# A change to a kernel

A Trainium2 kernel in raw Bass for eight cores. Each change is traced through the code before it is run; then its result is given, and at the end why.

## The inputs

From the reference program:

~~~python
D_MODEL = 1024
BATCH = 1
SEQ = 2048
DEPTH = 1
CHUNK = 64
EPS = 1e-6
HG_WIDTH = D_MODEL // 2
HG_DK = 128
HG_DV = 128
HG_HEADS = HG_WIDTH // HG_DK
RW_WIDTH = D_MODEL - HG_WIDTH
RW_HEAD = 64
RW_HEADS = RW_WIDTH // RW_HEAD
RW_DECAY_LORA = 64
RW_A_LORA = 64
RW_GATE_LORA = 128
RW_GN_EPS = 64e-5
HG_COLS = 4 * HG_WIDTH
RW_COLS = 3 * RW_WIDTH + RW_DECAY_LORA + RW_A_LORA + RW_GATE_LORA
IN_COLS = HG_COLS + RW_COLS
D_FF = ((8 * D_MODEL // 3 + 255) // 256) * 256
kernel_name = 'hymba_hgrn2_rwkv7_hybrid_block'
_drawn_inputs = setup_inputs
def setup_inputs(seed: int = 0) -> dict:
    key = jax.random.key(seed)
    ks = jax.random.split(key, 24)
    f32 = jnp.float32
    nrm = lambda k, shape, s: jax.random.normal(k, shape, f32) * s
    return {
        'x': jax.random.normal(ks[0], (BATCH, SEQ, D_MODEL), f32),
        'norm1_w': 1.0 + nrm(ks[1], (DEPTH, D_MODEL), 0.05),
        'w_in': nrm(ks[2], (DEPTH, D_MODEL, IN_COLS), D_MODEL ** -0.5),
        'hg_lower_bounds': nrm(ks[3], (DEPTH + 1, HG_WIDTH), 0.1),
        'hg_norm_w': 1.0 + nrm(ks[4], (DEPTH, HG_WIDTH), 0.05),
        'rw_mix': jax.random.uniform(ks[5], (DEPTH, RW_COLS), f32),
        'rw_w0': jax.random.uniform(ks[6], (DEPTH, RW_WIDTH), f32, -5.0, -0.5),
        'rw_w2': nrm(ks[7], (DEPTH, RW_DECAY_LORA, RW_WIDTH), 0.1 * RW_DECAY_LORA ** -0.5),
        'rw_a0': nrm(ks[8], (DEPTH, RW_WIDTH), 0.5),
        'rw_a2': nrm(ks[9], (DEPTH, RW_A_LORA, RW_WIDTH), 0.5 * RW_A_LORA ** -0.5),
        'rw_g2': nrm(ks[10], (DEPTH, RW_GATE_LORA, RW_WIDTH), RW_GATE_LORA ** -0.5),
        'rw_k_k': 0.85 + nrm(ks[11], (DEPTH, RW_WIDTH), 0.05),
        'rw_k_a': 1.0 + nrm(ks[12], (DEPTH, RW_WIDTH), 0.05),
        'rw_r_k': nrm(ks[13], (DEPTH, RW_HEADS, RW_HEAD), 0.1),
        'rw_ln_w': 1.0 + nrm(ks[14], (DEPTH, RW_WIDTH), 0.05),
        'rw_ln_b': nrm(ks[15], (DEPTH, RW_WIDTH), 0.02),
        'w_out': nrm(ks[16], (DEPTH, D_MODEL, D_MODEL), D_MODEL ** -0.5),
        'norm2_w': 1.0 + nrm(ks[17], (DEPTH, D_MODEL), 0.05),
        'ffn_w1': nrm(ks[18], (DEPTH, D_MODEL, D_FF), D_MODEL ** -0.5),
        'ffn_w3': nrm(ks[19], (DEPTH, D_MODEL, D_FF), D_MODEL ** -0.5),
        'ffn_w2': nrm(ks[20], (DEPTH, D_FF, D_MODEL), D_FF ** -0.5),
        'final_norm_w': 1.0 + nrm(ks[21], (D_MODEL,), 0.05),
    }
def setup_inputs(seed=0):
    import zlib
    import numpy as np
    out = dict(_drawn_inputs(seed))
    spreads = {}
    factors = {'hg_lower_bounds': 8.0,
     'hg_norm_w': 2.844,
     'rw_w2': 8.0,
     'rw_k_k': 3.921,
     'rw_k_a': 2.761,
     'rw_ln_w': 3.086,
     'rw_ln_b': 7.759,
     'norm2_w': 2.686}
    for name, (base, spread) in spreads.items():
        noise = np.random.default_rng([zlib.crc32(name.encode()), seed]).standard_normal(out[name].shape)
        drawn = base * np.exp(spread * noise) if base else spread * noise
        out[name] = __import__('jax').numpy.asarray(drawn.astype(out[name].dtype))
    for name, factor in factors.items():
        out[name] = (out[name] * factor).astype(out[name].dtype)
    return out
~~~

## The kernel

This version passes the check below. Parts that the changes do not touch are left out, as marked.

~~~python
from contextlib import ExitStack
import concourse.bass as bass
from concourse import mybir
F32 = mybir.dt.float32
F32R = mybir.dt.float32r
I32 = mybir.dt.int32
ALU = mybir.AluOpType
ACT = mybir.ActivationFunctionType
AX = mybir.AxisListType
CORES = 8
P = 128
CHUNK = 64
BLOCK = 512
# ... lines 14 to 22 left out
class Stages:
    def __init__(self, sem, names, ahead=0):
        self.sem, self.names, self.ahead, self.next = sem, names.split(), ahead, 0
    def at(self, step, name):
        return (step + self.ahead) * len(self.names) + self.names.index(name) + 1
    def one(self, name):
        assert self.names[self.next] == name, (self.names[self.next], name)
        self.next = (self.next + 1) % len(self.names)
        return 1
# ... lines 32 to 34 left out
def split_hi(eng, hi, raw):
    return eng.activation(hi, raw, ACT.Copy)
def split_lo(eng, lo, raw, hi):
    return eng.tensor_tensor(lo, raw, hi.bitcast(F32), ALU.subtract)
# ... lines 39 to 44 left out
def preparation(nc, ctx, dims, consts, A):
    W, COL = dims["W"], dims["COL"]
    U = W // P
# ... lines 48 to 86 left out
    def vector_part(dve):
        dve.wait_ge(loaded, 16 * len(tables))
        made_step(dve, dve.tensor_scalar(cols("omm", 14), cols("mix", 14), -1.0, 1.0, ALU.mult, ALU.add))
        made_step(dve, dve.tensor_scalar(cols("omka"), cols("k_a"), -1.0, 1.0, ALU.mult, ALU.add))
# ... lines 91 to 95 left out
    def bounds_part(dve):
        dve.wait_ge(made_act, 1)
        made_step(dve, dve.tensor_tensor(cols("low1"), cols("low0"), cols("low1"), ALU.add))
        made_step(dve, dve.reciprocal(cols("low1"), cols("low1")))
        made_step(dve, dve.tensor_tensor(cols("lb"), cols("low0"), cols("low1"), ALU.mult))
        made_step(dve, dve.tensor_scalar(cols("oml"), cols("lb"), -1.0, 1.0, ALU.mult, ALU.add))
# ... lines 102 to 148 left out
def recur(nc, dims, consts, A, S, channels, rows):
    D, T, W, OWN, COL = dims["D"], dims["T"], dims["W"], dims["OWN"], dims["COL"]
# ... lines 151 to 159 left out
    UNITS = U = W // P
    H = W // 64
    RW0 = 4 * W
    LORA0 = RW0 + 3 * W
    LAST = NB - 1
    OWN0 = BLOCK - OWN
    SLOTS = 2
# ... lines 167 to 172 left out
    w_in = A["w_in"]
# ... lines 174 to 177 left out
    for b in range(NB):
        tile_used(b, "dwda", 0, LORA0)
        for p in range(UNITS):
            for kind, first in (("k", RW0 + W), ("v", RW0 + 2 * W), ("f", W), ("i", 2 * W)):
# ... lines 182 to 184 left out
    for p in range(UNITS):
        for kind, first in (("r", RW0), ("q", 0), ("g", 3 * W)):
# ... lines 187 to 192 left out
    def project_slots(s):
        b, p = s // UNITS, s % UNITS
        if s < STEPS:
            norm = "n0 d0 n1 d1 n2 d2 n3 d3 " if p == 0 else ""
            return ("first " + norm + "k0 k1 k2 k3 v0 v1 v2 v3 f0 f1 f2 f3 i0 i1 i2 i3").split()
# ... lines 198 to 219 left out
    with ExitStack() as ctx:
        def sb(name, shape, dt=F32):
            return ctx.enter_context(nc.sbuf_tensor("r_" + name, shape, dt))
        def sem(name):
            return ctx.enter_context(nc.semaphore("r_" + name))
        hT = rows.split
        raw = [rows.raw[:, i].rearrange("p (k c) -> p k c", k=KT) for i in range(SLOTS)]
        wt = [[sb(f"w_hi{i}", [P, KT, P], F32R), sb(f"w_lo{i}", [P, KT, P], F32R)] for i in range(SLOTS)]
# ... lines 228 to 235 stand in the diff
        m_own = sb("m_own", [P, OWN + 2])
        t = {k: sb("t_" + k, [P, BLOCK]) for k in "k e1 e2 cs dm dx qq ln kk kp ak".split()}
        to = {k: sb("own_" + k, [P, OWN]) for k in "r e s".split()}
# ... lines 239 to 244 stand in the diff
        bk_ch, v_ch, hg_ch = sb("bk_ch", [P, U, 2, P]), sb("v_ch", [P, U, P]), sb("hg_ch", [P, U, 2, P])
        bk = [sb(f"bk{i}", [P, 2, W]) for i in range(2)]
        uv = [sb(f"uv{i}", [P, 2, U, 2, 64]) for i in range(2)]
        sc = [sb(f"sc{i}", [P, 2, U, 64]) for i in range(2)]
        pf = [sb(f"pf{i}", [P, H, 64]) for i in range(2)]
        at = sb("at", [P, H, 64])
# ... lines 251 to 261 left out
        def was(buf, inner):
            return buf[:, :].rearrange(f"p (a b) -> p a b", b=inner)
        rho = [was(t["k"], P), was(t["e1"], P)]
        rk_ch = was(t["e2"], P)
# ... lines 266 to 272 stand in the diff
        oh = xt[:, :, :].rearrange("p (t k) c -> p t (k c)", k=D // BLOCK)
        bank = [ctx.enter_context(nc.psum_tensor(f"r_bank{i}", [P, 512], F32)) for i in range(8)]
        b4 = [b[:, :].rearrange("p (a b) -> p a b", a=4) for b in bank]
        b8 = [b[:, :].rearrange("p (a b) -> p a b", a=8) for b in bank]
        bp = [b[:, :].rearrange("p (a b c) -> p a b c", a=4, b=2) for b in bank]
        RU, NS, HK, RY, HO = 2, 3, 4, 5, 6
        SMALL = bank[7]
        ybank = [b8[g][:, 0:4] for g in range(2)]
        zbank = [b8[g][:, 4:8] for g in range(2)]
        half = [slice(g * U, (g + 1) * U) for g in range(2)]
        ROWS = [slice(0, 64), slice(64, 128)]
# ... lines 284 to 289 stand in the diff
        NADD = Stages(sem("norm_adds"), "a1 a2 a3 a", ahead=1)
# ... lines 291 to 298 stand in the diff
        RDVE = Stages(sem("rw_dve"), "k w1 cs dm dx a1 v mx kk alpha kappa beta", ahead=1)
        RPOOL = Stages(sem("rw_pool"), "ck cv sk sv t kp ak", ahead=1)
        HACT = Stages(sem("hg_act"), "ef nf sf lf qq ee dd i", ahead=1)
        HDVE = Stages(sem("hg_dve"), "f1 kf cs dm kt", ahead=1)
        GACT, GATE = Stages(sem("own_gate_act"), "mixg expg"), Stages(sem("own_gate_dve"), "pg g1 sdg")
        FACT, FPOOL = Stages(sem("own_factor_act"), "pp qq"), Stages(sem("own_factor_pool"), "kp")
# ... lines 305 to 320 left out
        BDVE = Stages(sem("b_dve"), "a0 m0 ha0 a1 m1 ha1", ahead=2)
# ... lines 322 to 347 left out
        (load_tables, make_constants, make_tables, make_bounds, make_exponentials), constants, tables_made = \
            preparation(nc, ctx, dims, consts, A)
        block = ctx.enter_context(nc.Block())
        @block.sync
        def _(sp):
            ahead = [0]
            def load_x(b):
                sp.wait_ge(NHI.sem, NHI.at(b - 1, "hi3"))
                sp.wait_ge(NLO.sem, NLO.at(b - 1, "lo3"))
                x_t = A["x_t"][:, b * BLOCK:(b + 1) * BLOCK].rearrange("(k p) t -> p k t", p=P)
# ... lines 358 to 386 left out
            def prefetch_slot(n, name):
                if name == "turn" and FIRST - 1 <= n < NT:
                    sp.wait_ge(WLO.sem, WLO.at(NW - 1, "w"))
                    rows.load(sp, A["w_out"], n - FIRST + 1, rows.raw)
            def project_slot(s, name):
# ... lines 392 to 396 left out
                if name == "k2" and p == 0 and b < LAST:
# ... lines 398 to 412 left out
            def load_a(n):
# ... lines 414 to 418 left out
                sp.dma_start(bk_ch[ROWS[1], :, :, :], rw[ROWS[1], :, 2:4]).then_inc(ldA, 16)
                for k in range(2):
                    sp.dma_start(bk_ch[ROWS[0], :, :, ROWS[1 - k]], rw[ROWS[0], :, 2:4, ROWS[k]]).then_inc(ldA, 16)
                sp.dma_start(v_ch[:, :, :], rw[:, :, 4]).then_inc(ldA, 16)
                if is_own(n):
# ... lines 424 to 429 left out
                    if n == FIRST:
                        sp.dma_start(g2[:, :], A["rw_g2"]).then_inc(loaded_o, 16)
                        for dst, src in ((lnw, A["rw_ln_w"]), (lnb, A["rw_ln_b"])):
# ... lines 433 to 446 left out
                if name == ("z32" if last_of_block or n + 2 == FIRST else "r1") and n + 2 < NT:
                    load_a(n + 2)
                if name == "n1" and 0 <= n + 1 < NT:
                    load_h(n + 1)
# ... lines 451 to 458 stand in the diff
                    if n >= -2 and n + 2 != FIRST:
                        mix_slot(n, name)
                    for q in ps:
                        project_slot(n + LEAD, q)
# ... lines 463 to 466 left out
        def _(pe):
            begin(pe, [NPE, RPE, APE, *GPE, BPE, OBPE])
            def mm(out, lhs, rhs, start=True, stop=True):
                return pe.matmul(out, lhs, rhs, start=start, stop=stop, skip_group_check=True)
            def A_turn(n):
# ... lines 472 to 474 left out
                for b, src, name in ((0, v_ch, "v"), (1, bk_ch[:, :, 0], "bk0")):
                    pe.wait_ge(GDVE[b].sem, GDVE[b].at(n - 1, "pfin"))
                    for u in range(U):
                        last = pe.transpose(b4[b][:, u], src[:, u], ident[:, :])
                    last.then_inc(APE.sem, APE.one(name))
            def A_turn1(n):
# ... lines 481 to 483 left out
                for u in range(U):
                    last = pe.transpose(b4[0][:, u], bk_ch[:, u, 1], ident[:, :])
                last.then_inc(APE.sem, APE.one("bk1"))
            def A_bonus(n):
                pe.wait_ge(AACT.sem, AACT.at(n, "bk0"))
                for u in range(U):
                    last = mm(bank[1][:, 2 * u:2 * u + 2], rk_ch[:, u], headsel[:, :])
                last.then_inc(OAPE.sem, OAPE.one("bonus"))
            def A_scores(n, s, c):
# ... lines 493 to 501 left out
                for u in range(U):
                    for par in range(2):
                        rows = slice(64 * par, 64 * par + 64)
                        for r in ROWS:
                            held = b4[0 if r == rows else 1]
                            last = mm(held[r, u, 0:64], bk_ch[rows, u, c, r], al[s][rows, u, t])
                            if is_own(n):
                                last = mm(held[r, u, 64:128], bk_ch[rows, u, c, r], rho[s][rows, u, t])
                last.then_inc(APE.sem, APE.one(f"sc{c}"))
            def A_y(n, l):
                i = LEVELS.index(l)
                pe.wait_ge(APOOL.sem, APOOL.at(n, f"b{l}"))
                for g in range(2):
# ... lines 515 to 518 left out
                    for u in range(U):
                        for r in ROWS:
                            last = mm(ybank[g][r, u], bl[(i + 1) % 2][r, g * U + u], ts[r, g * U + u])
                    last.then_inc(GPE[g].sem, GPE[g].one(f"y{l}"))
            def A_z(n, l):
                for g in range(2):
# ... lines 525 to 534 left out
                    for u in range(U):
                        for r in ROWS:
                            last = mm(zbank[g][r, u], turned[r, g * U + u], other[r, g * U + u])
                    last.then_inc(GPE[g].sem, GPE[g].one(f"z{l}"))
            def B_r(n, s, c):
# ... lines 540 to 547 left out
                for u in range(U):
                    for par in range(2):
                        mm(b8[RU][ROWS[1 - par], u], sc[s][ROWS[par], c, u], uv[s][ROWS[par], c, u, par], start=(u == 0), stop=False)
                pe.wait_ge(BDVE.sem, BDVE.at(n - 1 + c, f"m{1 - c}"))
                for u in range(U):
                    for par in range(2):
                        last = mm(b8[RU][ROWS[1 - par], u], al[s][ROWS[par], u, t], nst[ROWS[par], u], start=False)
                last.then_inc(BPE.sem, BPE.one(f"r{c}"))
                if is_own(n):
# ... lines 557 to 559 left out
                    for u in range(U):
                        for par in range(2):
                            mm(b8[RY][ROWS[1 - par], c * U + u], sc_own[s][ROWS[par], c, U + u], uv[s][ROWS[par], c, u, par],
                               start=(u == 0), stop=False)
                            last = mm(b8[RY][ROWS[1 - par], c * U + u], rho[s][ROWS[par], u, t], nst[ROWS[par], u],
                                      start=False, stop=False)
                    last.then_inc(OBPE.sem, OBPE.one(f"q{c}"))
            def B_u(n, s, c):
# ... lines 568 to 570 left out
                for u in range(U):
                    for r in ROWS:
                        last = mm(b8[RU][r, U + u], pf[s][r, c * U + u], rneg[r, c * U + u])
                last.then_inc(BPE.sem, BPE.one(f"u{c}"))
            def B_n(n, s, c):
# ... lines 576 to 580 left out
                for u in range(U):
                    for par in range(2):
                        last = mm(b8[NS][ROWS[par], u], bk[s][:, c, u * P + 64 * par:u * P + 64 * par + 64], uv[s][:, c, u, par])
                last.then_inc(BPE.sem, BPE.one(f"n{c}"))
            def B_y(n, s, c):
                for u in range(U):
                    for par in range(2):
                        last = mm(b8[RY][ROWS[1 - par], c * U + u], sc_own[s][ROWS[1 - par], c, u], uv[s][ROWS[1 - par], c, u, par],
                                  start=False)
                last.then_inc(OBPE.sem, OBPE.one(f"y{c}"))
            def H_scores(n):
                pe.wait_ge(OBDVE.sem, OBDVE.at(o(n) - 1, "on"))
                for u in range(U):
                    last = mm(b4[HO][:, u], hg_ch[:, u, 0], hg_own[:, u, 0])
                last.then_inc(OBPE.sem, OBPE.one("hs"))
            def H_turn(src, b, s, name):
                for u in range(U):
                    last = pe.transpose(b4[b][:, u], src[:, u], ident[:, :])
                last.then_inc(s.sem, s.one(name))
            def H_o(n):
# ... lines 601 to 603 left out
                for u in range(U):
                    last = mm(b4[HO][:, u], hsc[:, u], itok[:, u], start=(u == 0), stop=False)
                last.then_inc(OBPE.sem, OBPE.one("ho"))
            def H_u(n, c):
# ... lines 608 to 612 left out
                for u in range(U):
                    last = mm(b4[HK][:, u], ktok[rows, u], itok[rows, u])
                last.then_inc(BPE.sem, BPE.one(f"hu{c}"))
            def H_q(n, c):
                pe.wait_ge(BPOOL.sem, BPOOL.at(n - 1 + c, f"hm{1 - c}"))
                for u in range(U):
                    last = mm(b4[HO][64 * c:64 * c + 64, u], hg_own[:, u, 0, 64 * c:64 * c + 64], hst[:, u], start=False)
                last.then_inc(OBPE.sem, OBPE.one(f"o{c}"))
            def keep_warm(count):
                for _ in range(count):
                    mm(SMALL[:, 0:P], ones[:, :], ident[:, :])
            def bank_free(w):
# ... lines 625 to 627 left out
                if kind == "dwda":
                    pe.wait_ge(LDVE.sem, LDVE.at(b, "pa"))
# ... lines 630 to 643 left out
            def product(b, kind, u, part, parts, first=0):
# ... lines 645 to 652 left out
                for k in range(KT * part // parts, KT * (part + 1) // parts):
                    last = three_passes(pe, prod(w)[:, first:BLOCK], (wt[w % SLOTS][0][:, k], wt[w % SLOTS][1][:, k]),
                                        (hT[0][:, k, first:BLOCK], hT[1][:, k, first:BLOCK]), k == 0, k == KT - 1)
                if part == parts - 1:
                    last.then_inc(PROD.sem, PROD.one("w"))
            def norm_sums(b):
# ... lines 659 to 661 left out
                pe.matmul(SMALL[:, :], ones[:, :], sums[:, 0], start=True, stop=True).then_inc(NPE.sem, NPE.one("sum"))
            def project_slot(s, name):
                if s >= STEPS:
                    if name in own_names[:NW - W0]:
                        kind, p = (name, 0) if name == "dg" else (name[0], int(name[1]))
                        product(LAST, kind, p, 0, 1, OWN0 - 2 if kind in ("dg", "r") else OWN0)
                    return
                b, p = s // UNITS, s % UNITS
# ... lines 670 to 684 stand in the diff
                if name == "f0":
                    pe.wait_ge(RACT.sem, RACT.at(s, "ea"))
                    pe.wait_ge(RACT.sem, RACT.at(s, "sq"))
                    pe.matmul(SMALL[:, :], headsum[:, :], t["kk"][:, :], start=True, stop=True).then_inc(RPE.sem, RPE.one("ss"))
                if name[0] in "kvfi" and name != "first":
                    product(b, name[0], p, int(name[1]), 4)
            def mix_slot(n, name):
# ... lines 692 to 745 left out
                elif name == "y4" and full:
                    pe.wait_ge(loaded_o, 48)
                    pe.wait_ge(BACT.sem, BACT.at(n, "U11"))
                    mm(bank[RU][:, :], sdg, g2[:, :]).then_inc(OBPE.sem, OBPE.one("gate"))
                elif name == "z4" and full:
# ... lines 751 to 757 stand in the diff
                    if n >= -1:
                        mix_slot(n, name)
                    for q in ps:
                        project_slot(n + LEAD, q)
        @block.scalar
        def _(act):
            begin(act, [rows.HI, NHI, LACT, RACT, HACT, XACT, YACT, AACT, *GACTS, BACT, OBACT])
            act.preload_act_table_set(ONE_SET)
            ahead = [0]
            def copy(dst, src, s, name, scale=1.0):
                act.activation(dst, src, ACT.Copy, scale=scale).then_inc(s.sem, s.one(name))
# ... lines 769 to 776 left out
            def weights_up_to(w):
                while ahead[0] <= w:
# ... lines 779 to 782 left out
                    split_hi(act, wt[w_ % SLOTS][0][:, :, :], raw[w_ % SLOTS][:, :, :]).then_inc(WHI.sem, WHI.one("w"))
# ... lines 784 to 787 left out
                act.activation(e, e, ACT.Ln, bias=column(prm, COL["one"])).then_inc(s.sem, s.one(ln))
                act.wait_ge(s.sem, s.at(n, ln))
                exp(dst, e, s, stage, -1.0)
            def shifted(dst, src, mixcol, s, stage):
                act.activation(dst, src, ACT.Copy, scale=column(prm, mixcol)).then_inc(s.sem, s.one(stage))
# ... lines 793 to 800 left out
            def root(b):
                act.wait_ge(NPE.sem, NPE.at(b, "sum"))
                act.wait_ge(NSC.sem, NSC.at(b - 1, "x3"))
                act.activation(rstds[:, :], SMALL[:, :], ACT.Ln, scale=1.0 / D, bias=column(prm, COL["eps"]))\
# ... lines 805 to 807 left out
            def hi(b, j):
# ... lines 809 to 811 left out
                split_hi(act, hT[0][:, 2 * j:2 * j + 2, :], xt[:, 2 * j:2 * j + 2]).then_inc(NHI.sem, NHI.one(f"hi{j}"))
            def chunk_decays(unit, b, scale, s):
                at_ = slice(unit * NC + b * BC, unit * NC + (b + 1) * BC)
                exp(keepE[:, at_], t["cs"][:, CHUNK // 2::CHUNK], s, "ee", scale)
                exp(keepL[:, at_], t["dm"][:, CHUNK - 1::CHUNK], s, "dd", scale)
            def inputs(s):
# ... lines 818 to 822 left out
                act.activation(out["i"][:, :], prod(w)[:, :], ACT.Copy).then_inc(HACT.sem, HACT.one("i"))
# ... lines 824 to 849 left out
            def project_slot(s, name):
# ... lines 851 to 865 left out
                elif name == "k0" and p == 0:
# ... lines 867 to 870 left out
                    act.wait_ge(RPOOL.sem, RPOOL.at(s - 1, "sk"))
                    shifted(m["k"][:, 1:BLOCK + 1], prod(where[b, "dwda", 0])[:, :], COL["mix"] + 3 * UNITS, LACT, "mixa")
                elif name == "k1" and p == 0:
                    act.wait_ge(LDVE.sem, LDVE.at(b, "pa"))
# ... lines 875 to 881 stand in the diff
                    act.wait_ge(PROD.sem, PROD.at(where[b, "k", p], "w"))
                    act.wait_ge(RDVE.sem, RDVE.at(s - 1, "k"))
                    act.wait_ge(LDVE.sem, LDVE.at(b, "pa"))
                    act.wait_ge(RPOOL.sem, RPOOL.at(s - 1, "sk"))
                    act.wait_ge(LPOOL.sem, LPOOL.at(b, "sa"))
                    shifted(m["k"][:, 1:BLOCK + 1], prod(where[b, "k", p])[:, :], COL["mix"] + UNITS + p, RACT, "mk")
                elif name == "v1":
                    act.wait_ge(RPE.sem, RPE.at(s, "w"))
                    act.wait_ge(HDVE.sem, HDVE.at(s - 1, "kf"))
                    act.wait_ge(LDVE.sem, LDVE.at(b, "rec"))
                    exp(t["e1"][:, :], SMALL[:, :], RACT, "ew", -1.0, column(prm, COL["nw0"] + p))
                elif name == "v2":
# ... lines 894 to 896 left out
                    act.wait_ge(RPOOL.sem, RPOOL.at(s - 1, "ak"))
# ... lines 898 to 900 left out
                elif name == "v3":
                    act.wait_ge(RPE.sem, RPE.at(s, "a"))
                    act.wait_ge(RPOOL.sem, RPOOL.at(s - 1, "ak"))
                    exp(t["e2"][:, :], SMALL[:, :], RACT, "ea", -1.0, column(prm, COL["na0"] + p))
# ... lines 905 to 910 left out
                elif name == "f1":
                    act.wait_ge(RDVE.sem, RDVE.at(s, "a1"))
# ... lines 913 to 916 left out
                    exp(t["qq"][:, :], t["dm"][:, :], RACT, "qq", DECAY)
                    exp(t["dx"][:, :], t["dx"][:, :], RACT, "px", -DECAY)
                    if own:
                        act.wait_ge(NLO.sem, NLO.at(LAST, "lo3"))
                        exp(own_pp[:, p], t["dm"][:, OWN0:BLOCK], FACT, "pp", -DECAY)
# ... lines 922 to 943 left out
                elif name == "i3":
                    act.wait_ge(HDVE.sem, HDVE.at(s, "dm"))
                    act.wait_ge(RDVE.sem, RDVE.at(s, "beta"))
                    exp(t["qq"][:, :], t["dm"][:, :], HACT, "qq", -1.0)
                    chunk_decays(UNITS + p, b, 1.0, HACT)
                    if own:
                        exp(own_qq[:, p], t["dm"][:, OWN0:BLOCK], FACT, "qq", 1.0)
                weights_up_to(split_at(s, name))
            def mix_slot(n, name):
                s, t_, m_ = n % 2, (n + 1) % 2, n + 1
                ahead, now, full = m_ < NT, n >= 0, is_own(n)
                if ahead:
                    if name == "turn":
# ... lines 957 to 960 left out
                        for c in range(2):
                            for par in range(2):
                                copy(uv[t_][ROWS[par], c, :, par], bp[0][ROWS[c], :, par], AACT, f"v{c}{par}")
# ... lines 964 to 986 left out
                elif name == "u0":
                    act.wait_ge(BPE.sem, BPE.at(n, "u0"))
                    for par in range(2):
                        copy(uv[s][ROWS[1 - par], 0, :, par], b8[RU][ROWS[1 - par], U:2 * U], BACT, f"U0{par}")
# ... lines 991 to 1000 left out
                elif name == "u1":
                    act.wait_ge(BPE.sem, BPE.at(n, "u1"))
                    for par in range(2):
                        copy(uv[s][ROWS[1 - par], 1, :, par], b8[RU][ROWS[1 - par], U:2 * U], BACT, f"U1{par}")
                if not full:
                    return
                if name == "n1":
                    act.wait_ge(OBPE.sem, OBPE.at(o(n), "y1"))
                    for par in range(2):
                        act.activation(ry[ROWS[0], :, par], b8[RY][ROWS[1 - par], 0:U], ACT.Copy)
                    act.activation(ry[ROWS[1], :, 0], b8[RY][ROWS[1], U:2 * U], ACT.Copy)
                    copy(ry[ROWS[1], :, 1], b8[RY][ROWS[0], U:2 * U], OBACT, "ysb")
# ... lines 1013 to 1044 left out
        def _(dve):
# ... lines 1046 to 1068 left out
            def state(n, c):
# ... lines 1070 to 1072 left out
                tt(nst[:, :, :], nst[:, :, :], b8[NS][:, 0:U], ALU.add, BDVE, f"a{c}")
# ... lines 1074 to 1077 left out
            def add_h(n, c):
# ... lines 1079 to 1082 left out
                tt(hst[:, :, :], hst[:, :, :], b4[HK], ALU.add, BDVE, f"ha{c}")
            def total(dst, src, name):
                dve.tensor_reduce(dst, src, AX.X, ALU.add).then_inc(OBDVE.sem, OBDVE.one(name))
# ... lines 1086 to 1088 left out
            def weights_up_to(w):
                while ahead[0] <= w:
                    w_ = ahead[0]
                    dve.wait_ge(WHI.sem, WHI.at(w_, "w"))
                    split_lo(dve, wt[w_ % SLOTS][1][:, :, :], raw[w_ % SLOTS][:, :, :], wt[w_ % SLOTS][0][:, :, :])\
                        .then_inc(WLO.sem, WLO.one("w"))
                    ahead[0] += 1
            def unshift(dst, src, c, mm_, s, stage):
                dve.scalar_tensor_tensor(out=dst, in0=src, scalar=column(prm, COL["omm"] + c), in1=mm_,
                                         op0=ALU.mult, op1=ALU.add).then_inc(s.sem, s.one(stage))
            def one_plus(e, s, stage):
                dve.tensor_scalar(e, e, 1.0, None, ALU.add).then_inc(s.sem, s.one(stage))
# ... lines 1101 to 1108 left out
            def relative(s, n):
                cs = t["cs"][:, :].rearrange("p (c t) -> p c t", t=CHUNK)
                dve.wait_ge(s.sem, s.at(n, "cs"))
                dve.tensor_tensor(t["dm"][:, :].rearrange("p (c t) -> p c t", t=CHUNK), cs,
                                  cs[:, :, CHUNK // 2:CHUNK // 2 + 1].broadcast_to([P, BC, CHUNK]), ALU.subtract)\
                   .then_inc(s.sem, s.one("dm"))
            def scale(b, j):
                dve.wait_ge(NSQ.sem, NSQ.at(b, "rstd"))
                for k in (2 * j, 2 * j + 1):
                    last = dve.scalar_tensor_tensor(out=xt[:, k], in0=xt[:, k], scalar=column(prm, COL["nw1"] + k),
                                                    in1=rstds[:, :], op0=ALU.mult, op1=ALU.mult)
                last.then_inc(NSC.sem, NSC.one(f"x{j}"))
            def lo(b, j):
                dve.wait_ge(NHI.sem, NHI.at(b, f"hi{j}"))
                split_lo(dve, hT[1][:, 2 * j:2 * j + 2, :], xt[:, 2 * j:2 * j + 2], hT[0][:, 2 * j:2 * j + 2, :])\
# ... lines 1124 to 1140 left out
            def own_ended(w):
# ... lines 1142 to 1145 left out
                if kind == "r":
                    dve.wait_ge(XDVE.sem, XDVE.at(p, "r"))
                    dve.wait_ge(FACT.sem, FACT.at(UNITS - 1, "qq"))
                    dve.wait_ge(FPOOL.sem, FPOOL.at(UNITS - 1, "kp"))
# ... lines 1150 to 1161 left out
            def project_slot(s, name):
# ... lines 1163 to 1182 left out
                elif name == "k0" and p == 0:
                    dve.wait_ge(LACT.sem, LACT.at(b, "mixa"))
                    dve.wait_ge(LPOOL.sem, LPOOL.at(b, "ca"))
                    dve.wait_ge(RPOOL.sem, RPOOL.at(s - 1, "kp"))
                    unshift(t["k"][:, :], prod(where[b, "dwda", 0])[:, :], 3 * UNITS, m["k"][:, 0:BLOCK], LDVE, "pa")
                elif name == "k1" and p == 0:
                    dve.wait_ge(LACT.sem, LACT.at(b, "expa"))
                    one_plus(t["e1"][0:64, :], LDVE, "a1")
                    dve.wait_ge(LDVE.sem, LDVE.at(b, "a1"))
# ... lines 1192 to 1200 stand in the diff
                    dve.wait_ge(RPOOL.sem, RPOOL.at(s - 1, "kp"))
                    dve.wait_ge(LACT.sem, LACT.at(b, "copya"))
                    unshift(t["k"][:, :], prod(where[b, "k", p])[:, :], UNITS + p, m["k"][:, 0:BLOCK], RDVE, "k")
                elif name == "v1":
                    dve.wait_ge(RACT.sem, RACT.at(s, "ew"))
                    cap(t["e1"][:, :], RDVE, "w1")
                elif name == "v3":
                    dve.wait_ge(RACT.sem, RACT.at(s, "sg"))
                    dve.wait_ge(HACT.sem, HACT.at(s - 1, "ee"))
                    dve.tensor_tensor_scan(t["cs"][:, :], resets[:, :], t["e1"][:, :], 0.0, ALU.mult, ALU.add)\
                       .then_inc(RDVE.sem, RDVE.one("cs"))
# ... lines 1212 to 1215 left out
                    dve.wait_ge(RDVE.sem, RDVE.at(s, "dm"))
                    dve.tensor_tensor(t["dx"][:, :], t["dm"][:, :], t["e1"][:, :], ALU.subtract).then_inc(RDVE.sem, RDVE.one("dx"))
                elif name == "f0":
                    dve.wait_ge(RACT.sem, RACT.at(s, "ea"))
                    cap(t["e2"][:, :], RDVE, "a1")
                elif name == "f1":
# ... lines 1222 to 1226 left out
                    dve.wait_ge(RPE.sem, RPE.at(s, "ss"))
                    dve.tensor_scalar(t["ln"][:, :], SMALL[:, :], KK_GUARD, None, ALU.max).then_inc(RDVE.sem, RDVE.one("mx"))
                elif name == "f3":
# ... lines 1230 to 1235 left out
                    dve.wait_ge(RPOOL.sem, RPOOL.at(s, "kp"))
                    key(1, t["kp"], "kappa")
                elif name == "i0":
                    dve.wait_ge(HACT.sem, HACT.at(s, "ef"))
                    cap(t["e1"][:, :], HDVE, "f1")
                    dve.wait_ge(RPOOL.sem, RPOOL.at(s, "ak"))
                    key(0, t["ak"], "beta")
                elif name == "i2":
# ... lines 1244 to 1246 left out
                    dve.tensor_scalar(out["kt"][:, :], t["e1"][:, :], column(prm, COL["noml"] + p), column(prm, COL["oml"] + p),
                                      ALU.mult, ALU.add).then_inc(HDVE.sem, HDVE.one("kf"))
                    dve.wait_ge(HACT.sem, HACT.at(s, "lf"))
                    dve.wait_ge(RACT.sem, RACT.at(s, "ee"))
                    dve.tensor_tensor_scan(t["cs"][:, :], resets[:, :], t["dx"][:, :], 0.0, ALU.mult, ALU.add)\
                       .then_inc(HDVE.sem, HDVE.one("cs"))
# ... lines 1253 to 1260 left out
            def mix_slot(n, name):
                s, t_, m_ = n % 2, (n + 1) % 2, n + 1
                ahead, now, full = m_ < NT, n >= 0, is_own(n)
                if ahead:
# ... lines 1265 to 1280 left out
                    elif name == "sc1":
# ... lines 1282 to 1287 left out
                        tt(pst[:, :, :], pst[:, :, :], eye[:, :].unsqueeze(1).broadcast_to([P, H, 64]), ALU.add, ADVE, "Pi")
# ... lines 1289 to 1320 left out
                elif name == "y4":
# ... lines 1322 to 1324 left out
                    dve.scalar_tensor_tensor(out=ry8, in0=ystat.unsqueeze(2).broadcast_to([P, H, 64]), scalar=-1.0 / 64,
                                             in1=ry8, op0=ALU.mult, op1=ALU.add).then_inc(OBDVE.sem, OBDVE.one("ymu"))
# ... lines 1327 to 1335 left out
                elif name == "z16":
                    flat = ry[:, :, :, :].rearrange("p a b c -> p (a b c)")
                    dve.wait_ge(OBDVE.sem, OBDVE.at(o(n), "yn"))
                    tt(flat, flat, lnw[:, :], ALU.mult, OBDVE, "yw")
                    dve.wait_ge(OBDVE.sem, OBDVE.at(o(n), "yw"))
                    dve.wait_ge(OAPOOL.sem, OAPOOL.at(o(n), "bv"))
                    tt(ry[:, :, :, :], ry[:, :, :, :], bv[s], ALU.add, OBDVE, "yb")
                elif name == "y32":
                    dve.wait_ge(OBDVE.sem, OBDVE.at(o(n), "yb"))
                    dve.wait_ge(OBPE.sem, OBPE.at(o(n), "gate"))
                    tt(oh[:, o(n), W:D].rearrange("p (a b) -> p a b", a=H), b8[RU], ry8, ALU.mult, OBDVE, "gy")
                    dve.wait_ge(OBACT.sem, OBACT.at(o(n), "oe"))
                    tt(oh[:, o(n), 0:W].rearrange("p (a b) -> p a b", a=U), b4[HO], orstd.unsqueeze(2).broadcast_to([P, U, P]),
# ... lines 1349 to 1372 left out
        def _(pool):
# ... lines 1374 to 1416 left out
            def project_slot(s, name):
# ... lines 1418 to 1429 left out
                elif name == "k1":
                    pool.wait_ge(RDVE.sem, RDVE.at(s - 1, "k"))
                    pool.wait_ge(LDVE.sem, LDVE.at(b, "pa"))
# ... lines 1433 to 1441 left out
                elif name == "f2":
# ... lines 1443 to 1445 left out
                    if s > step(LAST, 0):
                        pool.wait_ge(FPOOL.sem, FPOOL.at(p - 1, "kp"))
                    pool.wait_ge(*tables_made)
                    pool.tensor_scalar(t["kp"][:, :], t["e2"][:, :], column(prm, COL["k_a"] + p), column(prm, COL["omka"] + p),
                                       ALU.mult, ALU.add).then_inc(RPOOL.sem, RPOOL.one("t"))
                    pool.wait_ge(RPOOL.sem, RPOOL.at(s, "t"))
                    pool.tensor_tensor(t["kp"][:, :], t["k"][:, :], t["kp"][:, :], ALU.mult).then_inc(RPOOL.sem, RPOOL.one("kp"))
                elif name == "f3":
                    if b == LAST:
                        pool.wait_ge(RPOOL.sem, RPOOL.at(s, "kp"))
                        pool.wait_ge(NLO.sem, NLO.at(LAST, "lo3"))
                        pool.tensor_scalar(own_kp[:, p], t["kp"][:, OWN0:BLOCK], column(prm, COL["r_k"] + p), None, ALU.mult)\
                            .then_inc(FPOOL.sem, FPOOL.one("kp"))
                    pool.wait_ge(RDVE.sem, RDVE.at(s, "kk"))
                    pool.wait_ge(RDVE.sem, RDVE.at(s - 1, "beta"))
                    pool.tensor_tensor(t["ak"][:, :], t["kk"][:, :], t["e2"][:, :], ALU.mult).then_inc(RPOOL.sem, RPOOL.one("ak"))
# ... lines 1462 to 1505 left out
class Rows:
    G = 256
    EARLY = 3
    def __init__(self, nc, ctx, D):
        self.D, self.GT = D, self.G // P
        self.raw = ctx.enter_context(nc.sbuf_tensor("rows_raw", [P, self.GT, D], F32))
# ... lines 1512 to 1520 left out
        before = q - 1 if q < self.EARLY else q - 2
# ... lines 1522 to 1526 left out
    def split_hi(self, eng, q, raw):
        count = sum(self.slot(i) == self.slot(q) for i in range(q + 1))
        eng.wait_ge(self.loaded[self.slot(q)], 16 * count)
        split_hi(eng, self.place[q % 2][0], raw[:, :, :]).then_inc(self.HI.sem, self.HI.one("dn"))
    def split_lo(self, eng, q, raw):
        eng.wait_ge(self.HI.sem, self.HI.at(q, "dn"))
        split_lo(eng, self.place[q % 2][1], raw[:, :, :], self.place[q % 2][0]).then_inc(self.LO.sem, self.LO.one("dn"))
def feed(nc, dims, consts, A, own, rows, out):
    D, DF, OT, COL = dims["D"], dims["F"], dims["OWN"] // P, dims["COL"]
    KT = D // P
    G = rows.G
    GROUPS = DF // G
# ... lines 1539 to 1542 left out
    OUTS = KT // GT
    ROWS = OUTS + GROUPS
    with ExitStack() as ctx:
        def sb(name, shape, dt=F32):
            return ctx.enter_context(nc.sbuf_tensor("f_" + name, shape, dt))
        def sem(name):
            return ctx.enter_context(nc.semaphore("f_" + name))
# ... lines 1550 to 1561 left out
        bank = [ctx.enter_context(nc.psum_tensor(f"f_bank{i}", [P, BLOCK], F32)) for i in range(8)]
# ... lines 1563 to 1580 left out
        def _(sp):
# ... lines 1582 to 1593 left out
            sp.dma_start(x[:, :, :], A["x"].rearrange("(t p) d -> p t d", p=P)).then_inc(loaded_x, 16)
            sp.dma_start(norm2_row, A["norm2_w"].partition_broadcast(P)).then_inc(loaded_n, 16)
            sp.dma_start(norm_row, A["final_norm_w"].partition_broadcast(P)).then_inc(loaded_n, 16)
# ... lines 1597 to 1674 left out
        def _(act):
            begin(act, [WHI, SACT, HACT])
            act.preload_act_table_set(ONE_SET)
            def split_up(g):
                act.wait_ge(loaded_up[g % RAW], (g // RAW + 1) * 32)
                act.wait_ge(UPE.sem, UPE.at(g - 2, "u1"))
                split_hi(act, up[g % 2][0][:, :, :, :], up_raw[g % RAW][:, :, :, :]).then_inc(WHI.sem, WHI.one("up"))
# ... lines 1682 to 1730 left out
        def _(dve):
# ... lines 1732 to 1784 left out
            for i in range(OT):
                dve.wait_ge(DPE.sem, DPE.at(ROWS - 1, f"d{i}"))
# ... lines 1787 to 1791 left out
def hymba(nc, A, out):
    D, T = A["x_t"].shape
    OWN = T // CORES
    W = D // 2
    U = W // P
# ... lines 1797 to 1804 left out
    A = dict(A)
    A["x"] = A["x"][0]
    for name in ("w_in", "rw_w2", "rw_a2", "rw_g2", "w_out", "ffn_w1", "ffn_w3", "ffn_w2"):
        A[name] = A[name][0]
    S = {
        "rw": nc.dram_tensor("s_rw", (NT, P, U * 6, P), F32).ap(),
        "hg": nc.dram_tensor("s_hg", (NT, P, U * 4, P), F32).ap(),
        "sdg": nc.dram_tensor("s_sdg", (OWN // P, P, 1, P), F32).ap(),
    }
    with ExitStack() as ctx:
        def sb(name, shape, dt=F32):
            return ctx.enter_context(nc.sbuf_tensor(name, shape, dt))
# ... lines 1817 to 1826 left out
def kernel(**inputs):
# ... lines 1828 to 1832 left out
    _, T, D = x.shape
# ... lines 1834 to 1852 left out
~~~

## The check

Each version is built for the chip and then run in the instruction-level simulator with its race detector on. The run must end, and the outputs must be finite and agree with the reference within bounds. A version can fail by a data race, a semaphore race, a deadlock, NaN or inf, wrong values, a read of memory that it has not written, or a refusal by the build. The simulator fills memory that was never written with NaN and refuses most reads of bytes that still belong to an earlier tile.

## Change 1, to the kernel above

~~~diff
--- before.py
+++ after.py
@@ -228,8 +228,8 @@
         xt = channels
         sums, squares = sb("sums", [P, 2, BLOCK]), sb("squares", [P, 2, BLOCK])
         rstds = sb("rstds", [P, BLOCK])
-        lora2 = sb("lora2", [P, W])
-        tda = sb("tda", [P, BLOCK])
+        w2hi, a2hi, lora2 = (sb(k, [P, W], F32R) for k in ("w2_hi", "a2_hi", "lora2"))
+        xw, xa = sb("xw", [P, BLOCK], F32R), sb("xa", [P, BLOCK], F32R)
         resets = sb("resets", [P, BLOCK])
         carry = sb("carry", [P, 16])
         m = {k: sb("m_" + k, [P, BLOCK + 1]) for k in "kv"}
@@ -239,6 +239,7 @@
         out = {k: sb("out_" + k, [P, BLOCK]) for k in ("al", "v", "kt", "i")}
         out_own = {k: sb("out_own_" + k, [P, OWN]) for k in ("rh", "rk")}
         out_bk = sb("out_bk", [P, BC, 2, CHUNK])
+        lora_raw = t["kp"]
         keepE, keepL = sb("keep_E", [P, 2 * U * NC]), sb("keep_L", [P, 2 * U * NC])
         own_pp, own_kp, own_qq = (xt[:, 2 * i:2 * i + 2].rearrange("p k (u t) -> p (k u) t", t=OWN) for i in range(3))
         al = [sb(f"al{i}", [P, U, P]) for i in range(2)]
@@ -266,7 +267,7 @@
         hg_own = sums[:, :, :].rearrange("p k (a t) -> p (k a) t", t=P).rearrange("p (u k) t -> p u k t", k=2)
         sc_own = [out_bk[:, :, :, :].rearrange("p (c h) k t -> p c (h k) t", c=2),
                   squares[:, :, :].rearrange("p c (h t) -> p c h t", h=H)]
-        g2, lnw, lnb = lora2, t["cs"], t["dm"]
+        g2, lnw, lnb = t["ak"], t["cs"], t["dm"]
         sdg = resets[:, 0:P]
         bv = [t[k][:, :].rearrange("p (u h t) -> p u h t", u=U, h=2) for k in ("dx", "qq")]
         hsc, gtok, sq = was(t["ln"], P), was(t["kk"], P), t["kp"][:, :]
@@ -284,6 +285,7 @@
         def prod(w):
             return bank[5 + w % 2]
         loaded_c, loaded_o, ready, masks_made = sem("loaded_consts"), sem("loaded_own_consts"), sem("ready"), sem("masks_made")
+        lora_hi, lora_lo = sem("lora_hi"), sem("lora_lo")
         loaded_x = [sem(f"loaded_x{i}") for i in range(PAIRS)]
         loaded_w = [sem(f"loaded_w{i}") for i in range(SLOTS)]
         NSQ = Stages(sem("norm_squares"), "s0 s1 s2 s3 ln rstd")
@@ -291,8 +293,8 @@
         NPE, NSC = Stages(sem("norm_sums"), "sum", ahead=1), Stages(sem("norm_scale"), "x0 x1 x2 x3", ahead=1)
         NHI, NLO = Stages(sem("norm_hi"), "hi0 hi1 hi2 hi3", ahead=1), Stages(sem("norm_lo"), "lo0 lo1 lo2 lo3", ahead=1)
         WHI, WLO, PROD = Stages(sem("split_hi"), "w"), Stages(sem("split_lo"), "w"), Stages(sem("product"), "w")
-        LACT = Stages(sem("lora_act"), "mixa expa copya", ahead=1)
-        LDVE = Stages(sem("lora_dve"), "pa a1 rec tanh", ahead=1)
+        LACT = Stages(sem("lora_act"), "mixa expa copya hiw", ahead=1)
+        LDVE = Stages(sem("lora_dve"), "pa a1 rec tanh loa low", ahead=1)
         LPOOL = Stages(sem("lora_pool"), "ca sa", ahead=1)
         RPE = Stages(sem("rw_pe"), "w a ss", ahead=1)
         RACT = Stages(sem("rw_act"), "mk ew lw sg sq ea mv la a qq px ln inv ee dd", ahead=1)
@@ -451,8 +453,8 @@
             load_x(0)
             loads_up_to(SLOTS - 1)
             load_tables(sp)
-            sp.dma_start(lora2[0:64, :], A["rw_w2"]).then_inc(loaded_c, 16)
-            sp.dma_start(lora2[64:128, :], A["rw_a2"]).then_inc(loaded_c, 16)
+            sp.dma_start(lora_raw[0:64, :], A["rw_w2"]).then_inc(loaded_c, 16)
+            sp.dma_start(lora_raw[64:128, :], A["rw_a2"]).then_inc(loaded_c, 16)
             loads_up_to(2 * SLOTS - 1)
             for n in range(-LEAD, NT):
                 for name, ps in slots(n):
@@ -670,15 +672,17 @@
                 if name[0] == "d":
                     product(b, "dwda", 0, int(name[1]), 4)
                 if name == "v0":
-                    pe.wait_ge(LACT.sem, LACT.at(b, "copya"))
-                    pe.wait_ge(LDVE.sem, LDVE.at(b, "tanh"))
+                    pe.wait_ge(lora_lo, 2)
+                    pe.wait_ge(LDVE.sem, LDVE.at(b, "low"))
                     pe.wait_ge(RDVE.sem, RDVE.at(s - 1, "mx"))
                     pe.wait_ge(NSQ.sem, NSQ.at(b, "ln"))
-                    pe.matmul(SMALL[:, :], lora2[0:64, p * P:(p + 1) * P], tda[0:64, :], start=True, stop=True)\
+                    pe.matmul(SMALL[:, :], w2hi[:, p * P:(p + 1) * P], xw[:, :], start=True, stop=False)
+                    pe.matmul(SMALL[:, :], lora2[0:64, p * P:(p + 1) * P], xw[0:64, :], start=False, stop=True)\
                       .then_inc(RPE.sem, RPE.one("w"))
                 if name == "v2":
                     pe.wait_ge(RACT.sem, RACT.at(s, "ew"))
-                    pe.matmul(SMALL[:, :], lora2[64:128, p * P:(p + 1) * P], tda[64:128, :], start=True, stop=True)\
+                    pe.matmul(SMALL[:, :], a2hi[:, p * P:(p + 1) * P], xa[:, :], start=True, stop=False)
+                    pe.matmul(SMALL[:, :], lora2[64:128, p * P:(p + 1) * P], xa[64:128, :], start=False, stop=True)\
                       .then_inc(RPE.sem, RPE.one("a"))
                 if name == "f2" and p == UNITS - 1 and b < LAST:
                     norm_sums(b + 1)
@@ -751,7 +755,6 @@
                     H_q(n, 1)
             pe.wait_ge(*constants)
             norm_sums(0)
-            pe.wait_ge(loaded_c, 32)
             pe.wait_ge(zeroed, ZEROED)
             for n in range(-LEAD, NT):
                 for name, ps in slots(n):
@@ -875,7 +878,17 @@
                     act.wait_ge(HDVE.sem, HDVE.at(s - 1, "kf"))
                     exp(t["e1"][0:64, :], t["k"][0:64, :], LACT, "expa", -2.0)
                     act.wait_ge(RPE.sem, RPE.at(s - 1, "a"))
-                    act.activation(tda[64:128, :], t["k"][64:128, :], ACT.Copy).then_inc(LACT.sem, LACT.one("copya"))
+                    split_hi(act, xa[64:128, :], t["k"][64:128, :]).then_inc(LACT.sem, LACT.one("copya"))
+                    if b == 0:
+                        act.wait_ge(loaded_c, 32)
+                        for r in ROWS:
+                            split_hi(act, w2hi[r, :], lora_raw[0:64, :])
+                        for r in ROWS:
+                            last = split_hi(act, a2hi[r, :], lora_raw[64:128, :])
+                        last.then_inc(lora_hi, 1)
+                elif name == "k2" and p == 0:
+                    act.wait_ge(LDVE.sem, LDVE.at(b, "tanh"))
+                    split_hi(act, xw[0:64, :], t["cs"][0:64, :]).then_inc(LACT.sem, LACT.one("hiw"))
                 elif name == "k1" and 0 < p < PAIRS and b < LAST:
                     squared(b + 1, p)
                 elif name == "v0":
@@ -1192,9 +1205,17 @@
                     dve.wait_ge(HACT.sem, HACT.at(s - 1, "ee"))
                     dve.reciprocal(t["cs"][0:64, :], t["e1"][0:64, :]).then_inc(LDVE.sem, LDVE.one("rec"))
                     dve.wait_ge(LDVE.sem, LDVE.at(b, "rec"))
-                    dve.wait_ge(RPE.sem, RPE.at(s - 1, "w"))
-                    dve.tensor_scalar(tda[0:64, :], t["cs"][0:64, :], 2.0, -1.0, ALU.mult, ALU.add)\
+                    dve.tensor_scalar(t["cs"][0:64, :], t["cs"][0:64, :], 2.0, -1.0, ALU.mult, ALU.add)\
                        .then_inc(LDVE.sem, LDVE.one("tanh"))
+                elif name == "k2" and p == 0:
+                    if b == 0:
+                        dve.wait_ge(lora_hi, 1)
+                        split_lo(dve, lora2[0:64, :], lora_raw[0:64, :], w2hi[0:64, :]).then_inc(lora_lo, 1)
+                        split_lo(dve, lora2[64:128, :], lora_raw[64:128, :], a2hi[64:128, :]).then_inc(lora_lo, 1)
+                    dve.wait_ge(LACT.sem, LACT.at(b, "copya"))
+                    split_lo(dve, xa[0:64, :], t["k"][64:128, :], xa[64:128, :]).then_inc(LDVE.sem, LDVE.one("loa"))
+                    dve.wait_ge(LACT.sem, LACT.at(b, "hiw"))
+                    split_lo(dve, xw[64:128, :], t["cs"][0:64, :], xw[0:64, :]).then_inc(LDVE.sem, LDVE.one("low"))
                 elif name == "v0":
                     dve.wait_ge(RACT.sem, RACT.at(s, "mk"))
                     dve.wait_ge(RPOOL.sem, RPOOL.at(s, "ck"))
~~~

### Trace

1. Hunks in order.
- Buffers: `lora2` becomes F32R; `w2hi`, `a2hi`, `xw`, `xa` are new; `tda` goes.
- `lora_raw = t["kp"]`, and `g2` moves from `lora2` to `t["ak"]`.
- New semaphores `lora_hi`, `lora_lo`. LACT gains `hiw`; LDVE gains `loa low`.
- SP loads the LoRA weights into `lora_raw`.
- PE: two accumulating matmuls per LoRA product into SMALL (bank 7), new waits, and `pe.wait_ge(loaded_c, 32)` removed.
- ACT k1/k2 and DVE k1/k2 at p == 0: new splits; the DVE wait on `RPE.at(s - 1, "w")` is gone.

2. Shapes and space. D = 1024, so W = 512 = BLOCK and `lora_raw` [128, 512] holds both [64, 512] weights. Before: `lora2` 2 KiB and `tda` 2 KiB per partition. After: five tiles of 2 KiB, a growth of 6 KiB. Several allocations are left out, so the total cannot be formed; this remains a residual risk.

3. Arithmetic. ACT writes `w2hi[r, :]` for both row halves from `lora_raw[0:64]`, so rows 0-63 and 64-127 both hold hi(w2). `xw[0:64]` is hi(tanh) and `xw[64:128]` is the remainder. The K=128 matmul therefore gives hi(w2)·(xhi + xlo). The second adds `lora2[0:64]` = lo(w2) times `xw[0:64]` = xhi. For a, `xa[64:128]` is hi and `xa[0:64]` lo; `a2hi` carries the same rows in both halves, and `lora2[64:128]` multiplies `xa[64:128]`. The halves match. Only lo·lo is dropped, which is tiny. Values are right.

4. Is the PSUM group sound? The first matmul has start=True, stop=False, the second start=False, both on `SMALL[:, :]`, with nothing between them on PE. By the Trainium skill's page on PSUM, the first clears the bits and overwrites, and the second then adds. That page warns that writes from different row tiles of one tiling mode may collide in a bank. Here the first matmul occupies all four row groups, and the second uses rows 0-63 or 64-127, which lie inside it. They are not two disjoint row tiles, and matmuls start and complete in program order. Between w and a, `RACT.at(s, "ew")` intervenes. No collision follows.

5. Operand legality. `split_lo(dve, xa[0:64, :], t["k"][64:128, :], xa[64:128, :])` has both inputs at partition 64. `xw[64:128]` takes both inputs at 0. The `lora2` halves take inputs both at 0 or both at 64. No instruction has two SBUF inputs in different quadrants, so the VectorE hang condition is not met. Outputs at another quadrant start at 0 or 64. F32R outputs come from ACT and DVE, as in the existing weight splits.

6. Stage counters. ACT increments mixa (k0), expa and copya (k1), hiw (k2): the string's order. DVE: pa (k0), a1, rec, tanh (k1), loa, low (k2): the string's order. `one` would assert otherwise. `at` uses `len(self.names)`, so later blocks move together; block 1's `low` is 2·6+6 = 18 with ahead=1. Whether the left-out lines 851-865 or 1163-1182 contain an earlier branch catching k2 at p == 0 is not shown.

7. First trip, block 0. SP issues two DMAs onto `loaded_c`; ACT waits for the full 32 before reading `lora_raw`. ACT's four splits run in strict FIFO and the last raises `lora_hi` to 1. DVE waits for it, then raises `lora_lo` twice. PE v0 waits for 2, so both lo halves and, through `lora_hi`, both hi tiles are written. The removed PE wait served `lora2`; the chain replaces it. One engine's compute increments on each of `lora_hi` and `lora_lo`, and the full 32 on `loaded_c`, leave no ambiguous wait.

8. Is `lora_raw` overwritten early? The first printed writer of `t["kp"]` is Pool f2, which reads `t["e2"]`. That is made by `ea`, which waits for `RPE.at(s, "a")`, which PE issues after v0's `lora_lo` wait; then capped as `a1`. Pool's exact wait is in lines 1443-1445, unseen, but to read a correct `e2` it must follow `a1`. DVE's `a1` is also after its own k2 splits. Ordered.

9. Write-after-read on `xw`/`xa` at block 1 (s = 4). Does removing `RPE.at(s - 1, "w")` expose step 3's matmuls? ACT k1 keeps `act.wait_ge(RPE.sem, RPE.at(s - 1, "a"))`, and a follows w in PE order, each increment on the second matmul. ACT then writes `xa[64:128]` and, at k2, `xw[0:64]`. DVE writes `xa[0:64]` after `copya` and `xw[64:128]` after `hiw`, both later than that wait. All four halves are covered. The in-place tanh no longer touches anything PE reads, so that DVE wait is not needed.

10. `t["cs"]` and `t["k"]`. tanh waits for `rec`. ACT waits for `tanh` before reading cs; DVE's `low` waits for `hiw`, which also orders its own tanh result, as the skill demands for a same-engine read-after-write. The next cs writer is DVE's v3 scan, behind `low` in the FIFO with ACT's read already finished. `loa` reads `t["k"][64:128]` after `copya`, and v0's `unshift` into `t["k"]` is later on DVE. Both clear.

11. Deadlock? ACT k2 needs DVE k1's tanh, which needs ACT's `expa` from early k1. DVE k2 needs ACT k1 (`copya`, `lora_hi`) and ACT k2 (`hiw`). PE v0 needs DVE k2. Neither new ACT wait needs the same step's v0: `RPE.at(s - 1, "a")` is the previous step, and `loaded_c` depends on SP issuing early. No cycle.

12. `g2` in `t["ak"]`. The last reader is DVE's `key(0, t["ak"], "beta")` at the last step. The load sits in `load_a(FIRST)`, behind the loads of `rw[..., 2:4]` from DRAM for a chunk of the last block. The printed names tie beta to those bytes, stored after `beta`, so a correct load must already wait on that store; the waits themselves are left out (414-418, 424-429). None of the printed own-phase aliases (`bv`, `hsc`, `gtok`, `sq`, `rho`, `rk_ch`) uses ak. PE waits for `loaded_o` 48 before reading it, and `g2` stays F32 beside `sdg`.

13. Weighing. No printed line yields a fault. The riskiest new access is `xw`/`xa` rewritten across blocks without the old DVE wait, closed by `act.wait_ge(RPE.sem, RPE.at(s - 1, "a"))` carried through `copya` and `hiw`. Next is the `g2` load into `t["ak"]`, whose waits are unseen, then the 6 KiB of growth. The forecast is a pass.

Verdict before the run: it passes the check (chance of passing: 82 in 100).

### Result

The version failed with a data race.

~~~text
RaceCondition: Single-core race (core 0)
WRITE(r_t_k) without proper synchronization with prior op READ(r_t_k) which is DVE instruction #38, but this WRITE is only synchronized with DVE instructions through #35.
Prior Instruction I-11361 : DVE TensorTensor wait:S[r_lora_act]>=7 out=[dt.float32r@r_xa_set:[[512, 64], [1, 512]]] in=[dt.float32@r_t_k_set+32768:[[512, 64], [1, 512]], dt.float32@r_xa_set+32768:[[512, 64], [1, 512]]] op=AluOpType.subtract  update:S[r_lora_dve]++1
Current Instruction I-11368 : DVE TensorScalarPtr wait:S[r_lora_act]>=7 out=[dt.float32@r_t_k_set:[[512, 128], [1, 512]]] in=[dt.float32@r_bank6_set:[[512, 128], [1, 512]], dt.float32@prm_set+18:[[88, 128], [1, 1]], dt.float32@r_m_k_set:[[513, 128], [1, 512]]] op0=AluOpType.mult reverse0=False op1=AluOpType.add reverse1=False apply_transpose=False is_tensor_scalar_addr=False is_scalar_tensor_tensor=True is_tensor_tensor_scan=False negate_second_output=False  update:S[r_rw_dve]++1
~~~

## Trying a fix

The message names a same-engine write after read: DVE #38, the `loa` split, reads `t["k"][64:128, :]`, and the `v0` `unshift` overwrites all of `t["k"]`. Step 10 relied on DVE program order, which the detector does not accept. Both instructions show `r_lora_act>=7`: `copya` of block 0 is (0+1)*4+2+1 = 7, so it covers ACT's read only. The nearest own completion known to DVE comes through `hiw`, which waited for `tanh`; with two `lora2` splits between, `tanh` is likely #35. The added `loa` line set the race off. The repair must make `v0` wait for `loa`. Waiting for `low`, the last LDVE stage, also leaves no increment of the block uncounted. The analogous `t["cs"]` reuse is covered by `low`, PE `w`, ACT `ew`, then DVE `v1`.

~~~diff
--- before.py
+++ after.py
@@ -1222,4 +1222,5 @@
                     dve.wait_ge(RPOOL.sem, RPOOL.at(s - 1, "kp"))
                     dve.wait_ge(LACT.sem, LACT.at(b, "copya"))
+                    dve.wait_ge(LDVE.sem, LDVE.at(b, "low"))
                     unshift(t["k"][:, :], prod(where[b, "k", p])[:, :], UNITS + p, m["k"][:, 0:BLOCK], RDVE, "k")
                 elif name == "v1":
~~~

At block 0 the new wait asks for (0+1)*6+5+1 = 12, a count that only completed `loa` and `low` can supply, so the write follows the read. Both precede `v0` on DVE, and `hiw` needs only `tanh`, so no cycle arises; later units find the count reached. No space or stage count changes. The remaining risk is a race hidden behind this one, chiefly the `g2` load into `t["ak"]`, whose waits are not printed. Chance of passing: 85 in 100.

The patched version passed the check.

The run confirms that waiting for `low` before the `v0` write removes the reported race; the version was not run on a chip. The patch cures the fault and keeps the whole change. It asks slightly more than the reader itself, since `low` also covers the later `xw` split. The retained `copya` wait is now implied. That #35 is `tanh` stays a guess, as the try says. No other printed place needs mending.

## Why change 1 failed

The rule that decides the case comes from the message: the detector wants VectorE's own earlier read ordered by a wait or an explicit drain before a later VectorE instruction overwrites it, not by queue order. Before the change the last reader of `t["k"]` was ACT's `tda[64:128, :]` copy, and `copya` covered it.

On the chip: the PSUM page says the VectorE queue is strict FIFO, and the VectorE page says the next op does not start until the pipe empties, but also that an op not held starts earlier. Its measured stale case is a read after a write, whereas the pair here is a write after a read. Whether this race would do harm on a chip is therefore not settled here, and it was not run on one.

The trace in hindsight. Step 10 went wrong: "`loa` reads `t["k"][64:128]` after `copya`, and v0's `unshift` into `t["k"]` is later on DVE. Both clear." Queue order was taken as completion order, although the same step demanded a semaphore for tanh on the same engine. The waits of the v0 branch are printed: `mk`, `ck`, `kp` and `copya`. PE's wait for `low` holds PE, and no wait in that branch leads back to it.

The same step closed cs by "behind `low` in the FIFO". The conclusion stands, but through the semaphore chain by which `low` reaches DVE's v1 wait; the FIFO reason was no proof.

Step 13's "No printed line yields a fault" falls with step 10. Step 11 counts `RPE.at(s - 1, "a")` among the new ACT waits, but that line is unchanged; the new ones are `loaded_c` and `LDVE.at(b, "tanh")`, and its finding of no cycle still stands.

Step 12 named unseen waits for `g2`; the patched version keeps that placement and passes.

To carry over. When a change adds a reader of a reused buffer, list the waits before the buffer's next write and check that one of them, directly or through a chain of waits, covers the new reader's completion, even when reader and writer share the VectorE queue.
